# A change to a kernel

A Trainium2 kernel in raw Bass. Each change is traced through the code before it is run; then its result is given, and at the end why.

## The inputs

From the reference program:

~~~python
D_MODEL = 1024
BATCH = 1
SEQ = 512
DEPTH = 1
MIX_WIDTH = D_MODEL
MOBA_WIDTH = MIX_WIDTH // 2
MOBA_HEAD_DIM = 64
MOBA_HEADS = MOBA_WIDTH // MOBA_HEAD_DIM
MOBA_BLOCK = 256
MOBA_TOPK = 3
QUERY_CHUNK = 128
GDN_WIDTH = MIX_WIDTH - MOBA_WIDTH
GDN_HEAD_DIM = 128
GDN_HEADS = GDN_WIDTH // GDN_HEAD_DIM
GDN_CONV = 4
GDN_CHUNK = 64
IN_SPLITS = (MOBA_WIDTH,) * 4 + (GDN_WIDTH,) * 4 + (GDN_HEADS, GDN_HEADS)
IN_WIDTH = sum(IN_SPLITS)
RMS_EPS = 1e-6
NEG_INF = -1e30
A_HEADS = 4
A_DK = 128
A_DV = 128
A_CHUNK = 64
A_QK_W = A_HEADS * A_DK
A_V_W = A_HEADS * A_DV
B_HEADS = 8
B_KV_GROUPS = 2
B_HPG = B_HEADS // B_KV_GROUPS
B_HEAD_DIM = 64
B_Q_W = B_HEADS * B_HEAD_DIM
B_KV_W = B_KV_GROUPS * B_HEAD_DIM
CMP_LEN = 32
CMP_STRIDE = 16
CMP_HIDDEN = 256
SEL_LEN = 64
SEL_TOPK = 16
WINDOW = 512
Q_BLOCK = 128
FORCE_SCORE = 1e4
NEG = -1e30
ROPE_THETA = 500000.0
ROT_DIM = B_HEAD_DIM // 4
D_FF = 4 * D_MODEL
EPS = 1e-6
N_IN = int(sum(IN_SIZES))
def setup_inputs(seed=0):
    out = dict(first_inputs(seed))
    for name, value in second_inputs(seed + 1).items():
        if name != "x":
            out[name + "_2"] = value
    return out
def setup_inputs(seed=0):
    import zlib
    import numpy as np
    out = dict(_drawn_inputs(seed))
    spreads = {}
    factors = {'norm1_g_2': 5.4,
     'lb_param_2': 2.814,
     'hgrn_norm_g_2': 8.0,
     'cmp_pe_k_2': 8.0,
     'cmp_pe_v_2': 38.128,
     'cmp_w1_k_2': 2.87,
     'cmp_w2_k_2': 2.875,
     'norm2_g_2': 14.184,
     'final_g_2': 7.791}
    for name, (base, spread) in spreads.items():
        noise = np.random.default_rng([zlib.crc32(name.encode()), seed]).standard_normal(out[name].shape)
        drawn = base * np.exp(spread * noise) if base else spread * noise
        out[name] = __import__('jax').numpy.asarray(drawn.astype(out[name].dtype))
    for name, factor in factors.items():
        out[name] = (out[name] * factor).astype(out[name].dtype)
    return out
~~~

## The kernel

This version passes the check below. Parts that the changes do not touch are left out, as marked.

~~~python
from contextlib import ExitStack
import numpy as np
import concourse.bass as bass
from concourse import mybir
F32 = mybir.dt.float32
F32R = mybir.dt.float32r
I32 = mybir.dt.int32
ALU = mybir.AluOpType
ACT = mybir.ActivationFunctionType
AX = mybir.AxisListType.X
P = 128
T = 512
NT = T // P
D = 1024
KD = D // P
NC = 512
EPS = 1e-6
BIG = 1e30
H1, DH = 8, 64
HG, DG = 4, 128
N_CMP, CMP_C = 31, 32
N_GATE = 24
FF = 4096
LEVELS = (1, 2, 4, 8, 16, 32, 64)
HG_CHUNK = 64
UPS = 4
# ... lines 27 to 31 left out
GATE_SLABS = 4
BR_UNITS = 8
# ... lines 34 to 36 left out
U_DZ = U_D1 + UPS * D1_SLABS
# ... lines 38 to 40 left out
U_AI = U_B2 + UPS * B2_SLABS
U_Q2 = U_AI + UPS
U_GATE = U_Q2 + UPS * Q2_SLABS
U_BR = U_GATE + UPS * GATE_SLABS
U_O2 = U_BR + BR_UNITS
U_FF = U_O2 + UPS * O2_SLABS
SLAB_D1 = 1
SLAB_DZ = SLAB_D1 + D1_SLABS
SLAB_Q1 = SLAB_DZ + 1
SLAB_O1 = SLAB_Q1 + Q1_SLABS
SLAB_B2 = SLAB_O1 + O1_SLABS
SLAB_AI = SLAB_B2 + B2_SLABS
SLAB_Q2 = SLAB_AI + 1
SLAB_GATE = SLAB_Q2 + Q2_SLABS
SLAB_BR = SLAB_GATE + GATE_SLABS
SLAB_O2 = SLAB_BR + 4
SLAB_FF = SLAB_O2 + O2_SLABS
SLABS_HALF = FF1_SLABS + 2
U_HALF = UPS * FF1_SLABS + 2 * FF2_UNITS
N_UNITS = U_FF + FF_HALVES * U_HALF
RING = 4
PARTS = 2
def _columns(parts):
    at, out = 0, {}
    for name, n in parts:
        out[name] = (at, at + n)
        at += n
    return out, at
CONST_COLS, N_CONST = _columns(
    [("ident", P), ("tri", P), ("ones", P), ("future", P), ("rope_swap", P)]
    + [(f"level{s}", P) for s in LEVELS]
    + [("alibi", T), ("causal", T), ("restart", T), ("cmp_hide", NT * CMP_C), ("cmp_keep", NT * CMP_C),
       ("inv_freq", 1)])
PARAM_COLS, N_PARAM = _columns(
    [("norm_pre", KD), ("norm1", KD), ("norm2", KD), ("conv", 48), ("gdn_norm", 1), ("hgrn_norm", 1),
     ("lb", 8), ("a_log", HG), ("dt_bias", HG)])
def constant_table():
    c = np.zeros((P, N_CONST), np.float32)
    def put(name, value):
        a, b = CONST_COLS[name]
        c[:, a:b] = value
# ... lines 82 to 107 left out
def slab_units(w):
    k, n = w.shape
    w = np.pad(w, ((0, 0), (0, NC - n))) if n < NC else w
    return w.reshape(k // (2 * P), 2, P, NC).transpose(0, 2, 1, 3).reshape(-1, P, 2 * NC)
def by_partition(v):
    return v.reshape(-1, P).T
def two_blocks(nc, units, consts, params, x, w_ba, norm_post, final_g, positions, pe_kv, w1_kv, w2_kv, out):
    ctx = ExitStack()
    base = (nc.sbuf_base + 31) // 32 * 32
    KB = 1024
    def sb(name, shape, dtype, at):
        return nc.alloc_sbuf_tensor_at(name, shape, dtype, offset=base + int(at * KB))
    with ctx:
        def sem(name):
            return ctx.enter_context(nc.semaphore(name))
        C = sb("consts_sb", [P, N_CONST], F32, 0)
        PAR = sb("params_sb", [P, N_PARAM], F32, 14)
        SMALL = sb("small", [P, 384], F32, 14.5)
        raw = sb("w_raw", [P, RING, 2, NC], F32, 16)
        w_hi = sb("w_hi", [P, PARTS, 2, NC], F32R, 32)
        w_lo = sb("w_lo", [P, PARTS, 2, NC], F32R, 40)
        X = sb("residual", [P, NT, D], F32, 48)
        ht_hi = sb("ht_hi", [P, KD, T], F32R, 64)
        ht_lo = sb("ht_lo", [P, KD, T], F32R, 80)
        def const(name):
            a, b = CONST_COLS[name]
            return C[:, a:b]
        def param(name, k=0, n=1):
            a = PARAM_COLS[name][0] + k
            return PAR[:, a:a + n]
        ident = const("ident")
        PB = sb("feature_major", [P, 20, T], F32, 96)
        PA = sb("token_major", [P, 3, NT, NC], F32, 136)
        V1, Z1, DZ = PA[:, 0], PA[:, 1], PA[:, 2]
        xn = sb("normalized", [P, NT, D], F32, 160)
        wba = sb("w_ba_sb", [P, KD, 8], F32, 176)
# ... lines 144 to 147 left out
        KM = sb("gdn_k_tok", [P, HG, NT, DG], F32, 160)
        VM = sb("gdn_v_tok", [P, HG, NT, DG], F32, 168)
        GO = sb("gdn_out", [P, NT, HG, DG], F32, 112)
        g_names = ("KT", "TG", "IB", "EG", "DEC", "AT", "INT", "QD", "KBG", "KDEC", "VB", "U", "TI", "S")
        G = {n: sb(f"gdn_{n}", [P, HG, DG], F32, 176 + 2 * i) for i, n in enumerate(g_names)}
        sq = sb("gdn_squares", [P, NT, DG], F32, 204)
        G["VN"] = sb("gdn_new_values", [P, HG, DG], F32, 204)
        G["MA0"], G["MA1"], G["XS"], G["WN"] = G["TG"], G["IB"], G["EG"], G["DEC"]
        kz = sb("k_padded", [P, 4, 2, T], F32, 96)
        q_st1 = sb("q_staged", [P, 2, T], F32, 192)
        pr1 = sb("probs", [P, 4, T], F32, 180)
        pt1 = sb("probs_t", [P, 2, T], F32, 188)
        alibi = [sb("alibi_even", [P, T], F32, 176), sb("alibi_odd", [P, T], F32, 200)]
        mixed = sb("mixed", [P, NT, D], F32, 96)
        post_w = sb("norm_post_sb", [P, D], F32, 196)
        acc = [nc.alloc_psum_tensor(f"acc{b}", [P, NC], F32) for b in range(4)]
        aux = [nc.alloc_psum_tensor(f"aux{b}", [P, NC], F32) for b in range(4)]
        consts_in = sem("consts_in")
        x_in = [sem(f"x_in{t}") for t in range(NT)]
        wait_passed = sem("wait_passed")
        small_in = sem("small_in")
        raw_in = [sem(f"raw_in{j}") for j in range(RING)]
        hi_split = sem("hi_split")
        w_split = sem("w_split")
        unit_used = sem("unit_used")
        acc_ready = [sem(f"acc_ready{b}") for b in range(3)]
        acc_out = [sem(f"acc_out{b}") for b in range(4)]
        dve = sem("dve_step")
        flipped = sem("flipped")
        flip_hi = sem("flip_hi")
        flip_lo = sem("flip_lo")
        stored = sem("stored")
        class Steps:
            def __init__(self, eng, semaphore):
                self.eng, self.sem, self.at, self.made = eng, semaphore, 0, 0
            def __call__(self, instruction):
                self.at = self.at + 1
                self.made += 1
                instruction.then_inc(self.sem, 1)
                self.eng.wait_ge(self.sem, self.at)
            def loop(self, count, per, first=0):
                start = self.at
                with self.eng.Fori(first, first + count) as i:
                    self.at = i * per + (start - first * per)
                    before = self.made
                    yield i
                    assert self.made - before == per, (self.made - before, per)
                self.at = start + count * per
        def alone(eng):
            eng.sem_inc(wait_passed, 1)
        def split_product(pe, bank, first_operand, second_operand, start, stop):
            (ah, al), (bh, bl) = first_operand, second_operand
            nc.tensor.matmul(bank, ah, bh, start=start, stop=False)
            nc.tensor.matmul(bank, ah, bl, start=False, stop=False)
            return nc.tensor.matmul(bank, al, bh, start=False, stop=stop)
        def weight_piece(pe, unit, j, b, k0, hi, lo, slab, first, last, tokens_out):
            slot = j % PARTS
            if b == 0:
                pe.wait_ge(w_split, unit + 1)
            if first:
                pe.wait_ge(acc_out[b], slab)
            for kk in range(2):
                k = k0 + kk
                cols = slice(b * P, (b + 1) * P)
                if tokens_out:
                    w = (w_hi[:, slot, kk], w_lo[:, slot, kk])
                    a = (hi[:, k, cols], lo[:, k, cols])
                    done = split_product(pe, acc[b][:], a, w, first and kk == 0, last and kk == 1)
                else:
                    w = (w_hi[:, slot, kk, cols], w_lo[:, slot, kk, cols])
                    a = (hi[:, k], lo[:, k])
                    done = split_product(pe, acc[b][:], w, a, first and kk == 0, last and kk == 1)
            if b == 3:
                done.then_inc(unit_used, 1)
            elif last:
                done.then_inc(acc_ready[b], 1)
        def weight_slab(pe, unit, hi, lo, slab, tokens_out, units=UPS, operand=None):
            for j in range(units):
                if operand is not None:
                    pe.wait_ge(operand[0], operand[1] + (2 * j + 2))
                for b in range(4):
                    weight_piece(pe, unit + j, j, b, 2 * j, hi, lo, slab, j == 0, j == units - 1, tokens_out)
        def slab_in_pieces(pe, unit, hi, lo, slab, tokens_out, units=UPS):
            at = [0]
            def fill(n):
                for p in range(at[0], min(at[0] + n, 4 * units)):
                    j, b = divmod(p, 4)
                    weight_piece(pe, unit + j, j, b, 2 * j, hi, lo, slab, j == 0, j == units - 1, tokens_out)
                at[0] += n
            return fill
        def wait_bank(eng, b, slab, last_unit):
            if b < 3:
                eng.wait_ge(acc_ready[b], slab + 1)
            else:
                eng.wait_ge(unit_used, last_unit + 1)
        def flip_on_tensor(pe, source, chunks, count, tiles_ready):
            for k in range(chunks):
                n = count + k
                if n >= 4:
                    pe.wait_ge(flip_lo, n - 3)
                    pe.wait_ge(flip_hi, n - 3)
                for t in range(NT):
                    if k == 0 and tiles_ready is not None:
                        pe.wait_ge(tiles_ready, t + 1)
                    done = nc.tensor.transpose(aux[k % 4][:, t * P:(t + 1) * P], source(t, k), ident)
                done.then_inc(flipped, 1)
        def flip_hi_part(act, hi, chunks, count, weight):
            for k in range(chunks):
                act.wait_ge(flipped, count + k + 1)
                nc.scalar.activation(hi[:, k], aux[k % 4][:], ACT.Copy, scale=weight(k)).then_inc(flip_hi, 1)
        def flip_lo_part(eng, hi, lo, chunks, count, weight):
            for k in range(chunks):
                eng.wait_ge(flip_hi, count + k + 1)
                nc.vector.scalar_tensor_tensor(out=lo[:, k], in0=aux[k % 4][:], scalar=weight(k),
                                               in1=hi[:, k].bitcast(F32), op0=ALU.mult,
                                               op1=ALU.subtract).then_inc(flip_lo, 1)
        FLIP1, FLIP_MIXED = 0, KD
        FLIP2 = FLIP_MIXED + KD
        FLIP_A, FLIP_B = FLIP2 + KD, FLIP2 + KD + 4
        FLIP3 = FLIP_B + 4
        def rsqrt(step, v, y, t):
            step(nc.vector.tensor_scalar(y.bitcast(I32), v.bitcast(I32), -0.5, float(0x5f3759df),
                                         ALU.mult, ALU.add))
            for _ in range(3):
                step(nc.vector.scalar_tensor_tensor(out=t, in0=y, scalar=-0.5, in1=y,
                                                    op0=ALU.mult, op1=ALU.mult))
                step(nc.vector.tensor_tensor(t, t, v, ALU.mult))
                step(nc.vector.scalar_tensor_tensor(out=y, in0=t, scalar=1.5, in1=y,
                                                    op0=ALU.add, op1=ALU.mult))
        def small(a, n):
            return SMALL[:, a:a + n]
# ... lines 279 to 293 left out
        STEPS = H1 * NT
        MOBA, SELECTED, WINDOW = 0, STEPS, 2 * STEPS
        class Banks:
            def __init__(self, scores, flips, values, q_st, pr, pt):
                self.scores, self.flips, self.values = scores, flips, values
                self.q_st, self.pr, self.pt, self.ring = q_st, pr, pt, len(scores)
                self.lag = max(1, self.ring - 2)
        BODY = 2 * 8
        def attention_on_tensor(pe, first, B, keys, values, filler, bodies=(0, 2)):
            with pe.Fori(*bodies) as i:
                fill = filler(i)
                def scores(n):
                    if n >= BODY:
                        return
                    pair, (h, t) = n // 8, divmod(n % 8, NT)
                    if n % 8 == 0:
                        pe.wait_ge(q_staged, i * 2 + (first // 8 + pair + 1))
                    if n >= B.ring:
                        pe.wait_ge(biased, i * BODY + (first + n - B.ring + 1))
                    w = (t + 1) * P
                    nc.tensor.matmul(B.scores[n % B.ring][:, :w], B.q_st[:, pair, t * P:(t + 1) * P],
                                     keys(i, pair, h)[:, :w], start=True, stop=True).then_inc(scored, 1)
                def flip(n):
                    t = n % NT
                    pe.wait_ge(probs, i * BODY + (first + n + 1))
                    if n >= len(B.flips):
                        pe.wait_ge(probs_out, i * BODY + (first + n - len(B.flips) + 1))
                    for j in range(t + 1):
                        done = nc.tensor.transpose(B.flips[n % len(B.flips)][:, j * P:(j + 1) * P],
                                                   B.pr[:, n % B.ring, j * P:(j + 1) * P], ident)
                    done.then_inc(probs_flipped, 1)
                def weigh(n):
                    pair, (h, t) = n // 8, divmod(n % 8, NT)
                    pe.wait_ge(probs_out, i * BODY + (first + n + 1))
                    back = min(n, len(B.values) - 1)
                    pe.wait_ge(values_used, i * BODY + (first + n - back + 1))
                    for j in range(t + 1):
                        done = nc.tensor.matmul(B.values[n % len(B.values)][:, :DH],
                                                B.pt[:, n % 2, j * P:(j + 1) * P],
                                                values(i, pair, h, j), start=j == 0, stop=j == t)
                    done.then_inc(weighed, 1)
# ... lines 335 to 343 left out
        def attention_on_scalar(act, first, B, after_body, bodies=(0, 2)):
            with act.Fori(*bodies) as i:
                def move(n):
                    w = (n % NT + 1) * P
                    act.wait_ge(probs_flipped, i * BODY + (first + n + 1))
                    nc.scalar.activation(B.pt[:, n % 2, :w], B.flips[n % len(B.flips)][:, :w],
                                         ACT.Copy).then_inc(probs_out, 1)
# ... lines 351 to 366 left out
                def negate(n):
                    h, t = divmod(n % 8, NT)
                    w = (t + 1) * P
                    eng.wait_ge(scored, i * BODY + (first + n + 2))
                    if n >= B.ring:
                        eng.wait_ge(probs_flipped, i * BODY + (first + n - B.ring + 1))
                    alone(eng)
                    nc.vector.tensor_tensor_reduce(
                        out=B.pr[:, n % B.ring, :w], in0=B.scores[n % B.ring][:, :w], in1=bias(h)[:, T - w:],
                        scale=1.0, scalar=3.0e38, op0=ALU.add, op1=ALU.min,
                        accum_out=nmin[:, n:n + 1]).then_inc(biased, 1)
# ... lines 378 to 402 left out
        on = {n: sem(n) for n in names}
        def as_heads(bank):
            return bank[:].rearrange("p (h t) -> p h t", h=HG)
        def tile_of(buf, first, n):
            return buf[:, first:first + HG, bass.ts(n, P)]
        def heads(column):
            return column.rearrange("p (t h) -> p t h", h=HG)
        def spread(column, n):
            return column.unsqueeze(2).to_broadcast([P, HG, n])
        def each_head(table):
            return table.unsqueeze(1).to_broadcast([P, HG, table.shape[1]])
# ... lines 414 to 416 left out
        VH, AG, VSW = PA2[:, 0], PA2[:, 1], PA2[:, 2]
        YB = sb("y_b", [P, NT, NC], F32, 152)
        OA = sb("hgrn_out", [P, NT, HG, DG], F32, 152)
        hn = ("F", "LF", "KK", "B", "E", "EI", "ET", "QD", "KD", "KL", "QL", "KTM", "AM", "SS", "SQ")
        HB = {n: sb(f"hgrn_{n}", [P, T], F32, 160 + 2 * i) for i, n in enumerate(hn)}
# ... lines 422 to 445 left out
        ya_hi, ya_lo = sb("ya_hi", [P, 4, T], F32R, 120), sb("ya_lo", [P, 4, T], F32R, 196)
        yb_hi, yb_lo = sb("yb_hi", [P, 4, T], F32R, 112), sb("yb_lo", [P, 4, T], F32R, 160)
        mt_hi, mt_lo = sb("mt_hi", [P, KD, T], F32R, 128), sb("mt_lo", [P, KD, T], F32R, 144)
        TM = sb("merged_b", [P, 2, T], F32, 168)
# ... lines 450 to 464 left out
        CHUNKS = HG_CHUNK
        def chunked(buf):
            return buf[:].rearrange("p (t c s) -> p t c s", c=2, s=CHUNKS)
        FIRST_ROPED, N_ROPED = 8, 7
        def rotate(pe, bank, ch):
            nc.tensor.matmul(bank[:], const("rope_swap"), PB2[:, ch], start=True, stop=True)\
                .then_inc(on["rot_ready"], 1)
        def hgrn_head_on_tensor(pe, h, fill, with_rotary):
# ... lines 473 to 494 left out
            for t in range(NT):
# ... lines 496 to 498 left out
                if t:
                    done = nc.tensor.matmul(o, HB["QL"][:, t * P:(t + 1) * P], HB["SS"][:, (t - 1) * P:t * P],
                                            start=False, stop=True)
            done.then_inc(on["h_o"], 1)
            if with_rotary:
# ... lines 504 to 506 left out
        def pe_second(pe):
            flip_on_tensor(pe, lambda t, k: xn[:, t, k * P:(k + 1) * P], KD, FLIP2, on["normalized2"])
            with pe.Fori(0, B2_SLABS) as i:
                weight_slab(pe, i * UPS + U_B2, ht_hi, ht_lo, i + SLAB_B2, False, operand=(flip_lo, FLIP2))
            weight_slab(pe, U_AI, ht_hi, ht_lo, SLAB_AI, True)
            for b in range(4):
                pe.wait_ge(acc_out[b], SLAB_Q2)
            for by_token in (False, True):
                with pe.Fori(2 * by_token, 2 * by_token + 2) as h:
                    fill = slab_in_pieces(pe, h * UPS + U_Q2, ht_hi, ht_lo, h + SLAB_Q2, by_token)
                    hgrn_head_on_tensor(pe, h, fill, by_token)
            fill = slab_in_pieces(pe, U_GATE, ht_hi, ht_lo, SLAB_GATE, False)
            fill(1)
            pe.wait_ge(on["rot_used"], N_ROPED)
            rotate(pe, aux[0], FIRST_ROPED + N_ROPED - 1)
            fill(10)
            for kv in range(2):
# ... lines 524 to 536 left out
                if kv == 0:
# ... lines 538 to 541 left out
                    fill(1)
                    pe.wait_ge(flip_lo, FLIP_A + 2)
            pe.wait_ge(flip_lo, FLIP_A + 4)
            pe.wait_ge(w2_in, 16)
            for hh in range(2):
# ... lines 547 to 574 left out
                for g in range(2):
                    done = nc.tensor.matmul(aux[t % 2][:, g * 256:(g + 1) * 256], pct[:, t, g], vcz[:, g],
                                            start=True, stop=True)
                done.then_inc(on["c_values"], 1)
            pe.wait_ge(on["c_out"], NT)
            def branch_attention(first, s, filler, bodies):
                attention_on_tensor(pe, first, branch_banks, lambda i, pair, h: kz2[:, s, h],
                                    lambda i, pair, h, j: VSW[:, j, s * P + h * DH:s * P + (h + 1) * DH],
                                    filler, bodies)
            def gate_filler(slabs_before):
                return lambda i: slab_in_pieces(pe, i * UPS + (U_GATE + UPS * slabs_before), ht_hi, ht_lo,
                                                i + (SLAB_GATE + slabs_before), False)
            branch_attention(SELECTED, 0, gate_filler(1), (0, 2))
            branch_attention(WINDOW, 1, gate_filler(3), (0, 1))
            def branch_a_filler(i):
                halves = [slab_in_pieces(pe, U_BR + 2 * s, ya_hi, ya_lo, SLAB_BR + s, False, units=2)
                          for s in range(2)]
                done = [0]
                def fill(n):
                    halves[done[0] // 8](n)
                    done[0] += n
                return fill
            branch_attention(WINDOW, 1, branch_a_filler, (1, 2))
            pe.wait_ge(values_used, WINDOW + STEPS + 1)
            flip_on_tensor(pe, lambda t, k: YB[:, t, k * P:(k + 1) * P], 4, FLIP_B, None)
            with pe.Fori(0, 2) as s:
                weight_slab(pe, s * 2 + (U_BR + 4), yb_hi, yb_lo, s + (SLAB_BR + 2), False, units=2,
                            operand=(flip_lo, FLIP_B))
            with pe.Fori(0, O2_SLABS) as i:
                weight_slab(pe, i * UPS + U_O2, mt_hi, mt_lo, i + SLAB_O2, True, operand=(on["mt_lo_s"], 1))
            flip_on_tensor(pe, lambda t, k: xn[:, t, k * P:(k + 1) * P], KD, FLIP3, on["normalized3"])
            with pe.Fori(0, FF_HALVES) as f:
                with pe.Fori(0, FF1_SLABS) as i:
                    weight_slab(pe, f * U_HALF + i * UPS + U_FF, ht_hi, ht_lo, f * SLABS_HALF + i + SLAB_FF, False,
                                operand=(flip_lo, FLIP3))
                with pe.Fori(0, 2) as n:
                    weight_slab(pe, f * U_HALF + n * FF2_UNITS + (U_FF + UPS * FF1_SLABS), ff_hi, ff_lo,
                                f * SLABS_HALF + n + (SLAB_FF + FF1_SLABS), True, units=FF2_UNITS,
                                operand=(on["fflo_s"], f * 16 + 1))
        def hgrn_head_on_scalar(act, h):
            act.wait_ge(on["h_summed"], h + 1)
            nc.scalar.activation(HB["F"][:], PB2[:, h + 4], ACT.Tanh, scale=0.5).then_inc(on["h_th"], 1)
            act.wait_ge(on["h_f"], h + 1)
# ... lines 618 to 629 left out
        def act_second(act):
# ... lines 631 to 635 left out
            flip_hi_part(act, ht_hi, KD, FLIP2, lambda k: param("norm1", k))
            with act.Fori(0, B2_SLABS) as i:
                for b in range(4):
                    wait_bank(act, b, i + SLAB_B2, i * UPS + (U_B2 + UPS - 1))
# ... lines 640 to 646 left out
            nc.scalar.activation(c1, c1, ACT.Tanh, scale=0.5).then_inc(on["lb_tanh"], 1)
            for by_token in (False, True):
                with act.Fori(2 * by_token, 2 * by_token + 2) as h:
                    hgrn_head_on_scalar(act, h)
                    for b in range(4):
# ... lines 652 to 656 left out
            def move_tokens(kv, ch):
                for g in range(2):
                    src = PB2[g * DH:(g + 1) * DH, ch]
                    act.dma_start(kc2[0:DH, kv, g], src).then_inc(on["cmp_moved"], 16)
                    act.dma_start(kc2[DH:P, kv, g, 0:T - 1], src[:, 1:T]).then_inc(on["cmp_moved"], 16)
# ... lines 662 to 671 left out
            for kv in range(2):
# ... lines 673 to 686 left out
                if kv == 0:
                    flip_hi_part(act, ya_hi, 4, FLIP_A, lambda k: param("hgrn_norm"))
            for a in range(2):
                half = slice(2 * a, 2 * a + 2)
# ... lines 691 to 700 left out
            def gates_out(i, gate, at, slabs_before):
                for b in range(4):
                    wait_bank(act, b, i + (SLAB_GATE + slabs_before),
                              i * UPS + (U_GATE + UPS * slabs_before + UPS - 1))
                    alone(act)
                    nc.scalar.activation(gate[:, i * 4 + (at + b)], acc[b][:], ACT.Tanh,
                                         scale=0.5).then_inc(acc_out[b], 1)
# ... lines 708 to 737 left out
        TWO_PI_PARTS = (6.28125, 2029.0 / 2 ** 20, 2 * np.pi - 6.28125 - 2029.0 / 2 ** 20)
        ROUND = 1.5 * 2 ** 23
        def dve_second(eng, step):
            V = nc.vector
            def normalize(squares, target):
                eng.wait_ge(squares, NT)
                step(V.tensor_scalar(ss, ss, 1.0 / D, EPS, ALU.mult, ALU.add))
                rsqrt(step, ss, rstd, tmp4)
                for t in range(NT):
                    V.tensor_scalar(xn[:, t], X[:, t], rstd[:, t:t + 1], None, ALU.mult).then_inc(target, 1)
# ... lines 748 to 778 left out
            def rotary(bank, ch, n):
                turned = rope_t[:, n[1]]
                eng.wait_ge(on["rot_ready"], n[0] + 1)
                V.tensor_tensor(turned, bank[:], rope[:, 1], ALU.mult).then_inc(on["rot_used"], 1)
                step(V.tensor_tensor(PB2[:, ch], PB2[:, ch], rope[:, 0], ALU.mult))
                eng.wait_ge(on["rot_used"], n[0] + 2)
                V.tensor_tensor(PB2[:, ch], PB2[:, ch], turned, ALU.add).then_inc(on["roped"], 1)
                eng.wait_ge(on["roped"], n[0] + 1)
# ... lines 787 to 893 left out
            def tables_of(name, a):
                table = const(name)[:, 2 * a * CMP_C:2 * (a + 1) * CMP_C].rearrange("p (t c) -> p t c", t=2)
                return table.unsqueeze(2).to_broadcast([P, 2, 8, CMP_C])
            def per_row(column):
                return column.rearrange("p (t h) -> p t h", t=2)
            def each_column(column):
                return per_row(column).unsqueeze(3).to_broadcast([P, 2, 8, CMP_C])
# ... lines 901 to 921 left out
            def branch_a_out(s):
                for b in range(4):
                    chunk = gate_a[:, s * 4 + b]
                    wait_bank(eng, b, SLAB_BR + s, U_BR + 2 * s + 1)
                    V.scalar_tensor_tensor(out=chunk, in0=chunk, scalar=1.0, in1=acc[b][:], op0=ALU.add,
                                           op1=ALU.mult).then_inc(acc_out[b], 1)
            for first, branch, bodies in ((SELECTED, 1, (0, 2)), (WINDOW, 2, (0, 1)), (WINDOW, 2, (1, 2))):
                if bodies[0] == 0:
                    eng.wait_ge(values_used, first + 1)
                last = (first, bodies[0]) == (WINDOW, 1)
                attention_on_vector(
                    eng, first, branch_banks, step, lambda i, pair: PB2[:, i * 2 + (8 + pair)],
                    lambda h: const("causal"),
                    lambda i, pair, h, t: sg[:, t, bass.ds(i * 6 + (3 * pair + 12 * h + branch), 1)],
                    lambda i, pair, h, t: YB[:, t, bass.ds(i * 2 * DH + (pair * DH + 4 * DH * h), DH)],
                    lambda i, pair, n: branch_a_out(pair) if last and n == 7 else None, 0, bodies)
            flip_lo_part(eng, yb_hi, yb_lo, 4, FLIP_B, lambda k: 1.0)
            def merged_lo(s, b):
                eng.wait_ge(on["mt_hi_s"], s * 4 + (b + 1))
                V.scalar_tensor_tensor(out=mt_lo[:, s * 4 + b], in0=gate_b[:, s * 4 + b], scalar=0.5,
                                       in1=mt_hi[:, s * 4 + b].bitcast(F32), op0=ALU.mult,
                                       op1=ALU.subtract).then_inc(on["mt_lo_s"], 1)
            with eng.Fori(0, 2) as s:
                for b in range(4):
                    both = gate_b[:, s * 4 + b]
                    wait_bank(eng, b, s + (SLAB_BR + 2), s * 2 + (U_BR + 5))
                    V.scalar_tensor_tensor(out=TM[:, b % 2], in0=both, scalar=1.0, in1=acc[b][:], op0=ALU.add,
                                           op1=ALU.mult).then_inc(acc_out[b], 1)
                    eng.wait_ge(acc_out[b], s + (SLAB_BR + 3))
                    V.tensor_tensor(both, gate_a[:, s * 4 + b], TM[:, b % 2], ALU.add).then_inc(on["m_merged"], 1)
                    if b:
                        merged_lo(s, b - 1)
                merged_lo(s, 3)
            def add_to_residual(slab, last_unit, n):
                for b in range(4):
                    wait_bank(eng, b, slab, last_unit)
                    cols = X[:, b, bass.ts(n, NC)]
                    V.tensor_tensor(cols, cols, acc[b][:], ALU.add).then_inc(acc_out[b], 1)
            with eng.Fori(0, O2_SLABS) as i:
                add_to_residual(i + SLAB_O2, i * UPS + (U_O2 + UPS - 1), i)
            normalize(on["x3_squares"], on["normalized3"])
            flip_lo_part(eng, ht_hi, ht_lo, KD, FLIP3, lambda k: param("norm2", k))
            with eng.Fori(0, FF_HALVES) as f:
                with eng.Fori(0, FF1_SLABS) as i:
                    for b in range(4):
                        eng.wait_ge(acc_out[b], f * SLABS_HALF + i + (SLAB_FF + 1))
                        V.tensor_tensor(ff_s[:, b], ff_r[:, b], ff_r[:, b], ALU.mult).then_inc(on["square_s"], 1)
                    for b in range(4):
                        eng.wait_ge(on["ffhi_s"], f * 16 + i * 4 + (b + 1))
                        V.tensor_tensor(ff_lo[:, i * 4 + b], ff_s[:, b], ff_hi[:, i * 4 + b].bitcast(F32),
                                        ALU.subtract).then_inc(on["fflo_s"], 1)
                with eng.Fori(0, 2) as n:
                    add_to_residual(f * SLABS_HALF + n + (SLAB_FF + FF1_SLABS),
                                    f * U_HALF + n * FF2_UNITS + (U_FF + UPS * FF1_SLABS + FF2_UNITS - 1), n)
# ... lines 976 to 982 left out
        def sp_rest(sp):
            rows = out.rearrange("(t p) d -> p t d", p=P)
            for t in range(NT):
                sp.wait_ge(on["final_s"], t + 1)
                sp.dma_start(rows[:, t], xn[:, t]).then_inc(stored, 16)
            sp.wait_ge(stored, 16 * NT)
        block = ctx.enter_context(nc.Block())
        @block.sync
        def _(sp):
            for t in range(NT):
                sp.dma_start(X[:, t], x[t * P:(t + 1) * P]).then_inc(x_in[t], 16)
            sp.dma_start(C[:], consts).then_inc(consts_in, 16)
            sp.dma_start(PAR[:], params).then_inc(consts_in, 16)
            for j in range(RING):
                sp.dma_start(raw[:, j].rearrange("p k n -> p (k n)"), units[j]).then_inc(raw_in[j], 16)
            sp.dma_start(wba[:].rearrange("p k n -> p (k n)"), w_ba).then_inc(small_in, 16)
            with sp.Fori(1, N_UNITS // RING) as i:
                for j in range(RING):
                    sp.wait_ge(w_split, i * RING + (j - RING + 1))
                    sp.dma_start(raw[:, j].rearrange("p k n -> p (k n)"),
                                 units[i * RING + j]).then_inc(raw_in[j], 16)
            sp_rest(sp)
        @block.gpsimd
        def _(pool):
            def split(unit, i, j, reused):
                pool.wait_ge(raw_in[j], i * 16 + 16)
                if reused:
                    pool.wait_ge(unit_used, unit - (PARTS - 1))
                    alone(pool)
                slot = j % PARTS
                nc.gpsimd.tensor_copy(w_hi[:, slot], raw[:, j]).then_inc(hi_split, 1)
                pool.wait_ge(hi_split, unit + 1)
                nc.gpsimd.tensor_tensor(w_lo[:, slot], raw[:, j], w_hi[:, slot].bitcast(F32),
                                        ALU.subtract).then_inc(w_split, 1)
            pool.wait_ge(consts_in, 32)
            for j in range(RING):
                split(j, 0, j, j >= PARTS)
            with pool.Fori(1, N_UNITS // RING) as i:
                for j in range(RING):
                    split(i * RING + j, i, j, True)
        def delta_tile_on_tensor(pe, n, fill):
            def per_head(bank, left, right, start=True, stop=True):
                for h in range(HG):
                    done = nc.tensor.matmul(bank[:, h * P:(h + 1) * P], left(h), right(h), start=start, stop=stop)
                return done
            pe.wait_ge(on["tg_ready"], n + 1)
            nc.tensor.matmul(aux[0][:], const("ones"), G["TG"][:], start=True, stop=True)
            nc.tensor.matmul(aux[1][:], const("ones"), G["IB"][:], start=True, stop=True).then_inc(on["row_sums"], 1)
            fill(1)
            pe.wait_ge(on["o_out"], n + 1)
            per_head(aux[2], lambda h: G["KT"][:, h], lambda h: G["KT"][:, h])
            per_head(aux[3], lambda h: G["KT"][:, h],
                     lambda h: PB[:, h, bass.ts(n, P)]).then_inc(on["qk_ready"], 1)
            fill(5)
            pe.wait_ge(on["u0"], n + 1)
            for h in range(HG):
                done = nc.tensor.transpose(aux[0][:, h * P:(h + 1) * P], G["U"][:, h], ident)
            done.then_inc(on["t0"], 1)
            fill(1)
            pe.wait_ge(on["t0_out"], n + 1)
            for m in range(6):
                mask = G[f"MA{(m + 1) % 2}"]
                pe.wait_ge(on["masked"], n * 6 + m + 1)
                if m:
                    pe.wait_ge(on["merged"], n * 10 + 2 * m - 1)
                per_head(aux[1], lambda h: mask[:, h], lambda h: G["TI"][:, h]).then_inc(on["x_ready"], 1)
                fill(1)
                pe.wait_ge(on["x_out"], n * 6 + m + 1)
                if m:
                    pe.wait_ge(on["merged"], n * 10 + 2 * m)
                if m < 5:
                    per_head(aux[2], lambda h: G["U"][:, h], lambda h: G["XS"][:, h]).then_inc(on["tx_ready"], 1)
                per_head(aux[3], lambda h: G["XS"][:, h], lambda h: G["U"][:, h]).then_inc(on["tx_ready"], 1)
            pe.wait_ge(on["solved"], n + 1)
            per_head(aux[0], lambda h: G["KBG"][:, h], lambda h: G["U"][:, h]).then_inc(on["wt_ready"], 1)
            fill(1)
            pe.wait_ge(on["wn_out"], n + 1)
            for h in range(HG):
                nc.tensor.matmul(aux[1][:, h * P:(h + 1) * P], G["U"][:, h], G["VB"][:, h],
                                 start=True, stop=False)
                done = nc.tensor.matmul(aux[1][:, h * P:(h + 1) * P], G["WN"][:, h], G["S"][:, h],
                                        start=False, stop=True)
            done.then_inc(on["vn_ready"], 1)
            fill(2)
            pe.wait_ge(on["vn_out"], n + 1)
            for h in range(HG):
                nc.tensor.matmul(aux[2][:, h * P:(h + 1) * P], G["QD"][:, h], G["S"][:, h],
                                 start=True, stop=False)
                nc.tensor.matmul(aux[2][:, h * P:(h + 1) * P], G["INT"][:, h], G["VN"][:, h],
                                 start=False, stop=True)
            per_head(aux[3], lambda h: G["KDEC"][:, h], lambda h: G["VN"][:, h]).then_inc(on["o_ready"], 1)
        @block.tensor
        def _(pe):
            for count in (*acc_ready, scored):
                pe.sem_inc(count, 1)
            pe.wait_ge(consts_in, 32)
            flip_on_tensor(pe, lambda t, k: xn[:, t, k * P:(k + 1) * P], KD, FLIP1, on["normalized"])
            with pe.Fori(0, D1_SLABS) as i:
                weight_slab(pe, i * UPS + U_D1, ht_hi, ht_lo, i + SLAB_D1, False, operand=(flip_lo, FLIP1))
            pe.wait_ge(on["ba_split"], 2)
            for k in range(KD):
                done = split_product(pe, aux[2][:], (wba_hi[:, k], wba_lo[:, k]),
                                     (ht_hi[:, k], ht_lo[:, k]), k == 0, k == KD - 1)
            done.then_inc(on["ba_product"], 1)
            fill = slab_in_pieces(pe, U_DZ, ht_hi, ht_lo, SLAB_DZ, True)
            fill(2)
            pe.wait_ge(on["ba_row_out"], 1)
            for t in range(NT):
                done = nc.tensor.transpose(aux[3][:, t * 8:(t + 1) * 8], ba_row[0:8, t * P:(t + 1) * P],
                                           ident[0:8, 0:8])
            done.then_inc(on["ba_flipped"], 1)
            for n in range(12):
                fill(1)
                pe.wait_ge(on["conv_silu"], n + 2)
                if n >= 2:
                    pe.wait_ge(on["g_copy"], n - 1)
                for t in range(NT):
                    done = nc.tensor.transpose(aux[n % 2][:, t * P:(t + 1) * P],
                                               PB[:, n, t * P:(t + 1) * P], ident)
                done.then_inc(on["g_flip"], 1)
            pe.wait_ge(on["gate_sums"], 1)
            nc.tensor.matmul(aux[2][:, 0:16], const("tri"), gcol, start=True, stop=True)
            nc.tensor.matmul(aux[2][:, 16:32], const("ones"), gcol, start=True,
                             stop=True).then_inc(on["gate_cols"], 1)
            fill(2)
            pe.wait_ge(on["gate_done"], 1)
            for by_token in (False, True):
                with pe.Fori(2 * by_token, 2 * by_token + 2) as n:
                    fill = slab_in_pieces(pe, n * UPS + U_Q1, ht_hi, ht_lo, n + SLAB_Q1, by_token)
                    delta_tile_on_tensor(pe, n, fill)
            pe.wait_ge(on["k_padded"], 1)
            for b in range(4):
                pe.wait_ge(acc_out[b], SLAB_O1)
            attention_on_tensor(pe, MOBA, moba_banks, lambda i, pair, h: kz[:, i * 2 + pair, h],
                                lambda i, pair, h, j: V1[:, j, bass.ds(i * 2 * P + (pair * P + h * DH), DH)],
                                lambda i: lambda n: None)
            pe.wait_ge(on["go_done"], NT)
            pe.wait_ge(values_used, MOBA + STEPS + 1)
            flip_on_tensor(pe, lambda t, k: PA[:, 1 + k // 4, t, (k % 4) * P:(k % 4 + 1) * P], KD, FLIP_MIXED, None)
            with pe.Fori(0, O1_SLABS) as i:
                weight_slab(pe, i * UPS + U_O1, ht_hi, ht_lo, i + SLAB_O1, True, operand=(flip_lo, FLIP_MIXED))
            pe_second(pe)
# ... lines 1125 to 1208 left out
        def _(eng):
# ... lines 1210 to 1213 left out
            V = nc.vector
            def row_norm(squares, n, width):
                step(V.tensor_scalar(ss, ss, 1.0 / width, EPS, ALU.mult, ALU.add))
                rsqrt(step, ss, rstd, tmp4)
# ... lines 1218 to 1259 left out
            def prepare_tile(n):
                four = bass.ts(n, HG)
                step(V.tensor_tensor(G["TG"][:], each_head(const("tri")), spread(gcol[:, four], P), ALU.mult))
                step(V.tensor_copy(G["KT"][:], tile_of(PB, 4, n)))
                V.tensor_tensor(G["IB"][:], each_head(ident), spread(c_bk[:, four], P),
                                ALU.mult).then_inc(on["tg_ready"], 1)
# ... lines 1266 to 1284 left out
            step(V.memset(G["S"][:], 0.0))
            def delta_tile_on_vector(n, beside, after_solved, last):
                four = bass.ts(n, HG)
                eng.wait_ge(on["qk_ready"], n + 1)
# ... lines 1289 to 1300 left out
                def mask_level(m):
                    V.tensor_tensor(G[f"MA{(m + 1) % 2}"][:], G["AT"][:], each_head(const(f"level{LEVELS[m + 1]}")),
                                    ALU.mult).then_inc(on["masked"], 1)
# ... lines 1304 to 1327 left out
                    step(V.tensor_tensor(G["S"][:], G["S"][:], spread(egl[:, four], DG), ALU.mult))
                    step(V.tensor_tensor(G["S"][:], G["S"][:], as_heads(aux[3]), ALU.add))
# ... lines 1330 to 1333 left out
            def pad_keys(m):
                if m < 4:
                    step(V.memset(kz[:, m], 0.0))
                    for h in range(2):
                        step(V.tensor_copy(kz[h * DH:(h + 1) * DH, m, h], PB[h * DH:(h + 1) * DH, 16 + m]))
# ... lines 1339 to 1342 left out
            def make_alibi(n):
                step(V.tensor_copy(alibi[0][:], const("alibi")))
                V.tensor_scalar(alibi[1][:], const("alibi"), 0.5, None, ALU.mult).then_inc(on["k_padded"], 1)
# ... lines 1346 to 1350 left out
            def beside(i, pair, n):
                t = i * 2 + pair
                if n == 1:
                    step(V.tensor_tensor(GO[:, t], GO[:, t], spread(go_rs[:, bass.ts(t, HG)], DG), ALU.mult))
                if n == 5:
                    V.tensor_tensor(DZ[:, t], DZ[:, t], GO[:, t].rearrange("p h d -> p (h d)"),
                                    ALU.mult).then_inc(on["go_done"], 1)
                if n % NT == NT - 1:
                    bias = alibi[n // NT]
                    eng.wait_ge(biased, i * BODY + (MOBA + 8 * pair + n + 1))
                    step(V.tensor_scalar(bias[:], bias[:], 0.25, None, ALU.mult))
# ... lines 1362 to 1380 left out
def kernel(**inputs):
# ... lines 1382 to 1403 left out
    def put(name, value):
        p, q = PARAM_COLS[name]
        params[:, p:q] = value
# ... lines 1407 to 1433 left out
    aps = {k: nc.dram_tensor(k, v.shape, mybir.dt.from_np(v.dtype), kind="ExternalInput").ap()
           for k, v in arrays.items()}
    result = nc.dram_tensor("result", (T, D), F32, kind="ExternalOutput").ap()
# ... lines 1437 to 1440 left out
~~~

## The check

Each version is built for the chip and then run in the instruction-level simulator with its race detector on. The run must end, and the outputs must be finite and agree with the reference within bounds. A version can fail by a data race, a semaphore race, a deadlock, NaN or inf, wrong values, a read of memory that it has not written, or a refusal by the build. The simulator fills memory that was never written with NaN and refuses most reads of bytes that still belong to an earlier tile.

## Change 1, to the kernel above

~~~diff
--- before.py
+++ after.py
@@ -58,8 +58,9 @@
 SLABS_HALF = FF1_SLABS + 2
 U_HALF = UPS * FF1_SLABS + 2 * FF2_UNITS
 N_UNITS = U_FF + FF_HALVES * U_HALF
-RING = 4
-PARTS = 2
+RING = 2
+PARTS = 4
+LO_PARTS = 2
 def _columns(parts):
     at, out = 0, {}
     for name, n in parts:
@@ -124,8 +125,8 @@
         PAR = sb("params_sb", [P, N_PARAM], F32, 14)
         SMALL = sb("small", [P, 384], F32, 14.5)
         raw = sb("w_raw", [P, RING, 2, NC], F32, 16)
+        w_lo = sb("w_lo", [P, LO_PARTS, 2, NC], F32R, 24)
         w_hi = sb("w_hi", [P, PARTS, 2, NC], F32R, 32)
-        w_lo = sb("w_lo", [P, PARTS, 2, NC], F32R, 40)
         X = sb("residual", [P, NT, D], F32, 48)
         ht_hi = sb("ht_hi", [P, KD, T], F32R, 64)
         ht_lo = sb("ht_lo", [P, KD, T], F32R, 80)
@@ -167,7 +168,7 @@
         wait_passed = sem("wait_passed")
         small_in = sem("small_in")
         raw_in = [sem(f"raw_in{j}") for j in range(RING)]
-        hi_split = sem("hi_split")
+        hi_in = [sem(f"hi_in{j}") for j in range(PARTS)]
         w_split = sem("w_split")
         unit_used = sem("unit_used")
         acc_ready = [sem(f"acc_ready{b}") for b in range(3)]
@@ -200,8 +201,8 @@
             nc.tensor.matmul(bank, ah, bh, start=start, stop=False)
             nc.tensor.matmul(bank, ah, bl, start=False, stop=False)
             return nc.tensor.matmul(bank, al, bh, start=False, stop=stop)
-        def weight_piece(pe, unit, j, b, k0, hi, lo, slab, first, last, tokens_out):
-            slot = j % PARTS
+        def weight_piece(pe, unit, j, b, k0, hi, lo, slab, first, last, tokens_out, skip=0):
+            slot, lo_slot = (j + skip) % PARTS, j % LO_PARTS
             if b == 0:
                 pe.wait_ge(w_split, unit + 1)
             if first:
@@ -210,29 +211,29 @@
                 k = k0 + kk
                 cols = slice(b * P, (b + 1) * P)
                 if tokens_out:
-                    w = (w_hi[:, slot, kk], w_lo[:, slot, kk])
+                    w = (w_hi[:, slot, kk], w_lo[:, lo_slot, kk])
                     a = (hi[:, k, cols], lo[:, k, cols])
                     done = split_product(pe, acc[b][:], a, w, first and kk == 0, last and kk == 1)
                 else:
-                    w = (w_hi[:, slot, kk, cols], w_lo[:, slot, kk, cols])
+                    w = (w_hi[:, slot, kk, cols], w_lo[:, lo_slot, kk, cols])
                     a = (hi[:, k], lo[:, k])
                     done = split_product(pe, acc[b][:], w, a, first and kk == 0, last and kk == 1)
             if b == 3:
                 done.then_inc(unit_used, 1)
             elif last:
                 done.then_inc(acc_ready[b], 1)
-        def weight_slab(pe, unit, hi, lo, slab, tokens_out, units=UPS, operand=None):
+        def weight_slab(pe, unit, hi, lo, slab, tokens_out, units=UPS, operand=None, skip=0):
             for j in range(units):
                 if operand is not None:
                     pe.wait_ge(operand[0], operand[1] + (2 * j + 2))
                 for b in range(4):
-                    weight_piece(pe, unit + j, j, b, 2 * j, hi, lo, slab, j == 0, j == units - 1, tokens_out)
-        def slab_in_pieces(pe, unit, hi, lo, slab, tokens_out, units=UPS):
+                    weight_piece(pe, unit + j, j, b, 2 * j, hi, lo, slab, j == 0, j == units - 1, tokens_out, skip)
+        def slab_in_pieces(pe, unit, hi, lo, slab, tokens_out, units=UPS, skip=0):
             at = [0]
             def fill(n):
                 for p in range(at[0], min(at[0] + n, 4 * units)):
                     j, b = divmod(p, 4)
-                    weight_piece(pe, unit + j, j, b, 2 * j, hi, lo, slab, j == 0, j == units - 1, tokens_out)
+                    weight_piece(pe, unit + j, j, b, 2 * j, hi, lo, slab, j == 0, j == units - 1, tokens_out, skip)
                 at[0] += n
             return fill
         def wait_bank(eng, b, slab, last_unit):
@@ -587,7 +588,7 @@
             branch_attention(SELECTED, 0, gate_filler(1), (0, 2))
             branch_attention(WINDOW, 1, gate_filler(3), (0, 1))
             def branch_a_filler(i):
-                halves = [slab_in_pieces(pe, U_BR + 2 * s, ya_hi, ya_lo, SLAB_BR + s, False, units=2)
+                halves = [slab_in_pieces(pe, U_BR + 2 * s, ya_hi, ya_lo, SLAB_BR + s, False, units=2, skip=2 * s)
                           for s in range(2)]
                 done = [0]
                 def fill(n):
@@ -597,9 +598,9 @@
             branch_attention(WINDOW, 1, branch_a_filler, (1, 2))
             pe.wait_ge(values_used, WINDOW + STEPS + 1)
             flip_on_tensor(pe, lambda t, k: YB[:, t, k * P:(k + 1) * P], 4, FLIP_B, None)
-            with pe.Fori(0, 2) as s:
+            for s in range(2):
                 weight_slab(pe, s * 2 + (U_BR + 4), yb_hi, yb_lo, s + (SLAB_BR + 2), False, units=2,
-                            operand=(flip_lo, FLIP_B))
+                            operand=(flip_lo, FLIP_B), skip=2 * s)
             with pe.Fori(0, O2_SLABS) as i:
                 weight_slab(pe, i * UPS + U_O2, mt_hi, mt_lo, i + SLAB_O2, True, operand=(on["mt_lo_s"], 1))
             flip_on_tensor(pe, lambda t, k: xn[:, t, k * P:(k + 1) * P], KD, FLIP3, on["normalized3"])
@@ -1004,22 +1005,37 @@
             sp_rest(sp)
         @block.gpsimd
         def _(pool):
-            def split(unit, i, j, reused):
-                pool.wait_ge(raw_in[j], i * 16 + 16)
+            def round_in(unit, j, reused):
                 if reused:
                     pool.wait_ge(unit_used, unit - (PARTS - 1))
-                    alone(pool)
-                slot = j % PARTS
-                nc.gpsimd.tensor_copy(w_hi[:, slot], raw[:, j]).then_inc(hi_split, 1)
-                pool.wait_ge(hi_split, unit + 1)
-                nc.gpsimd.tensor_tensor(w_lo[:, slot], raw[:, j], w_hi[:, slot].bitcast(F32),
+                nc.gpsimd.dma_start(w_hi[:, j % PARTS].rearrange("p k n -> p (k n)"),
+                                    units[unit]).then_inc(hi_in[j % PARTS], 16)
+            def split(unit, i, j, reused):
+                pool.wait_ge(raw_in[j % RING], i * (16 * PARTS // RING) + 16 * (j // RING + 1))
+                alone(pool)
+                pool.wait_ge(hi_in[j], i * 16 + 16)
+                if reused:
+                    pool.wait_ge(unit_used, unit - (LO_PARTS - 1))
+                alone(pool)
+                nc.gpsimd.tensor_tensor(w_lo[:, j % LO_PARTS], raw[:, j % RING], w_hi[:, j].bitcast(F32),
                                         ALU.subtract).then_inc(w_split, 1)
+            for j in range(PARTS - 1):
+                round_in(j, j, False)
             pool.wait_ge(consts_in, 32)
-            for j in range(RING):
-                split(j, 0, j, j >= PARTS)
-            with pool.Fori(1, N_UNITS // RING) as i:
-                for j in range(RING):
-                    split(i * RING + j, i, j, True)
+            split(0, 0, 0, False)
+            round_in(PARTS - 1, PARTS - 1, False)
+            for j in range(1, PARTS):
+                split(j, 0, j, j >= LO_PARTS)
+                round_in(j + PARTS - 1, j - 1, True)
+            with pool.Fori(1, N_UNITS // PARTS - 1) as i:
+                for j in range(PARTS):
+                    split(i * PARTS + j, i, j, True)
+                    round_in(i * PARTS + (j + PARTS - 1), j + PARTS - 1, True)
+            last = N_UNITS // PARTS - 1
+            for j in range(PARTS):
+                split(last * PARTS + j, last, j, True)
+                if j == 0:
+                    round_in(N_UNITS - 1, PARTS - 1, True)
         def delta_tile_on_tensor(pe, n, fill):
             def per_head(bank, left, right, start=True, stop=True):
                 for h in range(HG):
~~~

### Trace

1. The diff in order.
- Constants: `RING = 2`, `PARTS = 4`, new `LO_PARTS = 2`.
- Buffers: `raw` shrinks, `w_lo` moves from 40 to 24 KiB, `w_hi` gets 4 slots at 32 KiB.
- Semaphores: `hi_split` goes, `hi_in[0..3]` comes, `raw_in` has 2 entries.
- `weight_piece`, `weight_slab`, `slab_in_pieces`: separate hi and lo slots, plus `skip`.
- `branch_a_filler` passes `skip=2 * s`. The yb loop becomes a Python loop with the same skip.
- Pool: `tensor_copy` into `w_hi` becomes `nc.gpsimd.dma_start` from `units`. The loops are rebuilt with a lead of 3 units.

2. Space. One slot is 2·512·4 = 4096 bytes per partition. `raw` is 2 slots, 16 to 24 KiB. `w_lo` is 2 slots, 24 to 32. `w_hi` is 4 slots, 32 to 48. `X` starts at 48. The three abut without overlap, and the total is unchanged.

3. Is the DMA legal? The source `units[unit]` is presumably F32 in DRAM and the destination is F32R in SBUF. The Trainium skill's DMA page says that a float32r destination always counts as a cast, and that a cast is allowed only on DMAs issued from GpSimd. This one is `nc.gpsimd.dma_start`. Both sides are [128, 1024], the same shape that SP loads into `raw`. The residue is computed from the `w_hi` actually stored (`raw - w_hi.bitcast(F32)`), so the split sum remains right even if the DMA's rounding differs from the copy's in the last bit. A plain bit copy would leave lo at zero and lose accuracy in the product, but the cast rule speaks against that.

4. `raw` ring. SP initially loads units 0 and 1. In the loop, unit u = 2i+j waits `w_split >= i*2 + (j-1)` = u-1, so units 0..u-2 are split, and u-2 held this slot. Unit 2 waits for 1, and unit 3 for 2. Pool waits `raw_in[j % 2] >= i*32 + 16*(j//2+1)`. Unit 0: slot 0, 16. Unit 2: slot 0, 32. Unit 5 (i=1, j=1): slot 1, 48, the third load of slot 1 after units 1 and 3. Unit 7: 64, the fourth. The counts agree. A slot's next load is issued only after the split that waited on the previous one, so only one DMA per semaphore is in flight.

5. `w_hi` prologue. `round_in(0..2)` write slots 0..2 without a wait; nothing used them. `split(0)`, then `round_in(3, 3, False)` writes slot 3, also fresh. For j=1: `split(1)`, then unit 4 into slot 0 with `unit_used >= 1`. For j=2: unit 5, slot 1, `>= 2`. For j=3: unit 6, slot 2, `>= 3`. Each wait covers the unit that held the slot four earlier.

6. Middle and end. i=1: `split(4)` then `round_in(7, 4)`, slot 0 by `4 % 4`? The second argument is `j + PARTS - 1` = 3 for j=0, so the slot is 3, correct for unit 7. j=1 gives unit 8 and argument 4, slot 0; j=3 gives unit 10, slot 2. The last loop trip is i = N/4-2, whose final round is 4(N/4-2)+6 = N-2. The tail splits N-4, rounds N-1 into slot 3, then splits the last three. Every unit is loaded once if N is a multiple of 4, which the old ring of 4 also needed to process all units.

7. `hi_in[j]` waits for `i*16+16`: unit 4i+j is load number i+1 of its slot. The next load into that slot is issued by Pool after this wait, in program order. No second DMA can fill the count.

8. Does a DMA overwrite hi data still read? Its readers are Pool's subtraction and PE's matmuls of unit u-4. PE waits `w_split >= unit+1` before the matmuls, and `unit_used` rises with the last b=3 matmul; TensorE completes matmuls in order. So `unit_used >= u-3` covers both readers. PE's read of the new DMA data is ordered by `hi_in` wait, subtraction, `w_split`, PE wait.

9. `w_lo`: unit u waits `unit_used >= u-1`, so u-2, the previous holder of slot u%2, is consumed. Units 0 and 1 need none; unit 2 has `j >= LO_PARTS` true and waits for 1.

10. The removed `hi_split` wait ordered a Pool read after a Pool write. Both inputs are now DMA data, each with a full-count wait. Successive subtractions write distinct `w_lo` slots and read nothing that the preceding one writes, so the missing ordering among Q7 cores has nothing to harm. `w_split` is attached to each subtraction, on a strict FIFO engine, and rises in order.

11. Deadlock? After `split(u)`, `round_in(u+3)` waits `unit_used >= u`, that is, unit u-1 consumed. Its `w_split` value u comes from a subtraction already issued. Its raw load needed only w_split up to u-2. `split(u+1)` then waits for the same u. In the tail, `split(N-1)` waits N-2, produced by PE from split units. No cycle appears.

12. PE slots. Hi slot must equal unit mod 4. Printed bases advance by `UPS` = 4 times whole slabs or by `BR_UNITS` = 8, so they keep residue 0 from `U_D1`, whose definition is left out along with some bases. Branch a: `U_BR + 2*s` with skip 0 and 2 gives slots 0,1 then 2,3. Branch b: `U_BR+4+2s`, again 0,1 then 2,3. The yb loop had to unroll for that, and all expressions accept an integer `s`; slab numbers `s + (SLAB_BR + 2)` are unchanged, as are the DVE's waits. Lo slots are 0,1 in each, and the bases are even.

13. Feed-forward. `f * 16` on `fflo_s` shows 16 chunks per half, that is 4 FF1 slabs and 2048 rows, so `FF2_UNITS` is 8 at 256 rows per unit. `U_HALF` = 16+16 = 32. Slab n starts at a multiple of 4, and j=0..7 gives j%4 correctly.

14. Names: `units` inside `round_in` is the kernel argument, not the helpers' parameter. `last` is local to Pool. `wait_passed` gets more increments but no printed wait. Semaphores grow by one net (+4 −1 −2); the total cannot be formed.

15. Left out in part: pe_second, finish, kernel and others. A hidden buffer aliasing 16 to 48 KiB cannot be checked.

16. The riskiest new access is the Pool DMA into `w_hi` while PE lags; `pool.wait_ge(unit_used, unit - (PARTS - 1))` closes it. The cast DMA is the remaining uncertainty. No fault follows from the printed lines, so a pass is the forecast.

Verdict before the run: it passes the check (chance of passing: 81 in 100).

### Result

The version passed the check. It also gave the right result on a Trainium2 chip.

## Why change 1 passed

A near version failed with a data race:

~~~text
RaceCondition: Single-core race (core 0)
READ(w_hi_54) without proper synchronization with prior op WRITE(w_hi_54) that updates hi_in0 to 368, but this READ only waited on hi_in0 >= 352. The prior op is SDMA packets on SWDGE queue 0 (qPoolDynamic) engines 0,1,2,3,4,5,6,7,8,9,10,11,12,13,14,15 (#88 on engine 0).
Prior Instruction I-273 :  PL DMACopy out=[dt.float32r@w_hi_54_set:[[4096, 128], [1, 1024]], R64[Pool_bcreg0_lo:Pool_bcreg0_hi]] in=[dt.float32@units_set:R[Pool_tmp_271][[1024, 128], [1, 1024]], R64[Pool_bcreg0_lo:Pool_bcreg0_hi]] queue=qPoolDynamic mode=Copy oob_is_err=True cce_op=AluOpType.bypass single_packet=False ant_dge_precooked=False  update:S[hi_in0]+=16
[cut]
~~~

From that version to this one:

~~~diff
--- before.py
+++ after.py
@@ -202,6 +202,6 @@
             nc.tensor.matmul(bank, ah, bl, start=False, stop=False)
             return nc.tensor.matmul(bank, al, bh, start=False, stop=stop)
-        def weight_piece(pe, unit, j, b, k0, hi, lo, slab, first, last, tokens_out):
-            slot, lo_slot = j % PARTS, j % LO_PARTS
+        def weight_piece(pe, unit, j, b, k0, hi, lo, slab, first, last, tokens_out, skip=0):
+            slot, lo_slot = (j + skip) % PARTS, j % LO_PARTS
             if b == 0:
                 pe.wait_ge(w_split, unit + 1)
@@ -223,16 +223,16 @@
             elif last:
                 done.then_inc(acc_ready[b], 1)
-        def weight_slab(pe, unit, hi, lo, slab, tokens_out, units=UPS, operand=None):
+        def weight_slab(pe, unit, hi, lo, slab, tokens_out, units=UPS, operand=None, skip=0):
             for j in range(units):
                 if operand is not None:
                     pe.wait_ge(operand[0], operand[1] + (2 * j + 2))
                 for b in range(4):
-                    weight_piece(pe, unit + j, j, b, 2 * j, hi, lo, slab, j == 0, j == units - 1, tokens_out)
-        def slab_in_pieces(pe, unit, hi, lo, slab, tokens_out, units=UPS):
+                    weight_piece(pe, unit + j, j, b, 2 * j, hi, lo, slab, j == 0, j == units - 1, tokens_out, skip)
+        def slab_in_pieces(pe, unit, hi, lo, slab, tokens_out, units=UPS, skip=0):
             at = [0]
             def fill(n):
                 for p in range(at[0], min(at[0] + n, 4 * units)):
                     j, b = divmod(p, 4)
-                    weight_piece(pe, unit + j, j, b, 2 * j, hi, lo, slab, j == 0, j == units - 1, tokens_out)
+                    weight_piece(pe, unit + j, j, b, 2 * j, hi, lo, slab, j == 0, j == units - 1, tokens_out, skip)
                 at[0] += n
             return fill
@@ -589,5 +589,5 @@
             branch_attention(WINDOW, 1, gate_filler(3), (0, 1))
             def branch_a_filler(i):
-                halves = [slab_in_pieces(pe, U_BR + 2 * s, ya_hi, ya_lo, SLAB_BR + s, False, units=2)
+                halves = [slab_in_pieces(pe, U_BR + 2 * s, ya_hi, ya_lo, SLAB_BR + s, False, units=2, skip=2 * s)
                           for s in range(2)]
                 done = [0]
@@ -599,7 +599,7 @@
             pe.wait_ge(values_used, WINDOW + STEPS + 1)
             flip_on_tensor(pe, lambda t, k: YB[:, t, k * P:(k + 1) * P], 4, FLIP_B, None)
-            with pe.Fori(0, 2) as s:
+            for s in range(2):
                 weight_slab(pe, s * 2 + (U_BR + 4), yb_hi, yb_lo, s + (SLAB_BR + 2), False, units=2,
-                            operand=(flip_lo, FLIP_B))
+                            operand=(flip_lo, FLIP_B), skip=2 * s)
             with pe.Fori(0, O2_SLABS) as i:
                 weight_slab(pe, i * UPS + U_O2, mt_hi, mt_lo, i + SLAB_O2, True, operand=(on["mt_lo_s"], 1))
~~~

The easiest place to break is the pairing of hi slots between Pool and PE. Pool loads unit u into slot u mod 4, while PE picks its slot from the position within a slab. The two agree for slabs of 4 or 8 units that start on a multiple of 4. The branch slabs have `units=2`, so every second one starts at residue 2. `slot, lo_slot = (j + skip) % PARTS, j % LO_PARTS` with `skip=2 * s` gives those slabs slots 2 and 3. The yb loop became `for s in range(2)`, so each half has its own fixed slots.

The near version used `j % PARTS`, so the second two-unit slabs read slots 0 and 1. Its message fits: `hi_in0` 352 is the 22nd load of slot 0, unit 84, and 368 is the 23rd, unit 88. Unit 88's load waits only for `unit_used >= 85`, so it may run while unit 86 is multiplied. Unit 86 belongs in slot 2, but without the skip it reads slot 0. The reader's instruction is cut from the message, but it must be PE: Pool's next read of slot 0 after that load is the subtraction of unit 88, and it waits for `hi_in0` 368. Whether unit 86 is in branch a or b depends on bases left out. The rule comes from the code: a reader must use the slot whose load its wait covers, here through `w_split`. That version's values on a chip: not run.

The trace in hindsight. The forecast was right. Step 12 decided it: hi slot equals unit mod 4, with slots 0,1 then 2,3 in both branches and the yb loop unrolled for that. Steps 5 and 8 give the waits that make those slots safe to reload, and step 9 does the same for the lo slots. Step 12 took the residue of `U_D1` and some bases from left-out lines, step 15 left open a hidden alias over 16 to 48 KiB, and step 3 guessed that `units` is F32, which the near version's message confirms with `dt.float32@units_set`. The passing check and the right result on the chip settle these doubts for this kernel, along with step 3's doubt whether the DMA into float32r is accepted and accurate enough.

To carry over. When a ring of buffers is deepened, compare the slot the producer takes from the running unit number with the slot the consumer takes from its local index, above all for groups shorter than the ring and for hardware loops whose slot is fixed at build time.
